# A change to a kernel

A Trainium2 kernel in raw Bass. Each change is traced through the code before it is run; then its result is given, and at the end why.

## The inputs

From the reference program:

~~~python
D_MODEL = 1024
BATCH = 1
SEQ = 256
DEPTH = 1
D_RNN = D_MODEL
N_RNN_BLOCKS = 8
RNN_BLOCK = D_RNN // N_RNN_BLOCKS
RNN_CONV_W = 4
LRU_C = 8.0
D_CONF = D_MODEL
CONF_CONV_W = 31
N_GROUPS = 4
EXPERTS_PER_GROUP = 8
N_EXPERTS = N_GROUPS * EXPERTS_PER_GROUP
TOP_K_IN_GROUP = 2
D_EXPERT = 256
RMS_EPS = 1e-6
LN_EPS = 1e-5
SPLITS = (D_RNN, 2 * D_RNN, 2 * D_RNN + D_CONF, 2 * D_RNN + 2 * D_CONF,
          2 * D_RNN + 2 * D_CONF + D_MODEL)
D_IN_PROJ = 2 * D_RNN + 2 * D_CONF + 2 * D_MODEL
kernel_name = "hawk_conformer_hmoe_block"
_drawn_inputs = setup_inputs
def setup_inputs(seed: int = 0) -> dict:
    key = jax.random.key(seed)
    ks = jax.random.split(key, 24)
    f32 = jnp.float32
    L = DEPTH
    def nrm(k, shape, scale):
        return jax.random.normal(k, shape, f32) * scale
    a0 = jax.random.uniform(ks[6], (L, D_RNN), f32, 0.9, 0.999)
    return {
        "x": jax.random.normal(ks[0], (BATCH, SEQ, D_MODEL), f32),
        "g_mix": 1.0 + nrm(ks[1], (L, D_MODEL), 0.01),
        "w_in": nrm(ks[2], (L, D_MODEL, D_IN_PROJ), D_MODEL ** -0.5),
        "rnn_conv_w": nrm(ks[3], (L, RNN_CONV_W, D_RNN), RNN_CONV_W ** -0.5),
        "rnn_conv_b": nrm(ks[4], (L, D_RNN), 0.01),
        "lru_w_r": nrm(ks[5], (L, N_RNN_BLOCKS, RNN_BLOCK, RNN_BLOCK), RNN_BLOCK ** -0.5),
        "lru_b_r": nrm(ks[7], (L, N_RNN_BLOCKS, RNN_BLOCK), 0.01),
        "lru_w_i": nrm(ks[8], (L, N_RNN_BLOCKS, RNN_BLOCK, RNN_BLOCK), RNN_BLOCK ** -0.5),
        "lru_b_i": nrm(ks[9], (L, N_RNN_BLOCKS, RNN_BLOCK), 0.01),
        "lru_a_param": jnp.log(a0) - jnp.log1p(-a0),
        "w_rnn_out": nrm(ks[10], (L, D_RNN, D_MODEL), D_RNN ** -0.5),
        "conf_conv_w": nrm(ks[11], (L, CONF_CONV_W, D_CONF), CONF_CONV_W ** -0.5),
        "conf_conv_b": nrm(ks[12], (L, D_CONF), 0.01),
        "conf_ln_g": 1.0 + nrm(ks[13], (L, D_CONF), 0.01),
        "conf_ln_b": nrm(ks[14], (L, D_CONF), 0.01),
        "w_conf_out": nrm(ks[15], (L, D_CONF, D_MODEL), D_CONF ** -0.5),
        "w_out": nrm(ks[16], (L, D_MODEL, D_MODEL), D_MODEL ** -0.5),
        "g_ffn": 1.0 + nrm(ks[17], (L, D_MODEL), 0.01),
        "w_group_router": nrm(ks[18], (L, D_MODEL, N_GROUPS), D_MODEL ** -0.5),
        "b_group_router": nrm(ks[19], (L, N_GROUPS), 0.01),
        "w_expert_router": nrm(ks[20], (L, D_MODEL, N_EXPERTS), D_MODEL ** -0.5),
        "b_expert_router": nrm(ks[21], (L, N_EXPERTS), 0.01),
        "w_gate": nrm(ks[22], (L, N_EXPERTS, D_MODEL, D_EXPERT), D_MODEL ** -0.5),
        "w_up": nrm(ks[23], (L, N_EXPERTS, D_MODEL, D_EXPERT), D_MODEL ** -0.5),
        "w_down": nrm(jax.random.fold_in(key, 99), (L, N_EXPERTS, D_EXPERT, D_MODEL), D_EXPERT ** -0.5),
        "g_final": 1.0 + nrm(jax.random.fold_in(key, 100), (D_MODEL,), 0.01),
    }
def setup_inputs(seed=0):
    import zlib
    import numpy as np
    out = dict(_drawn_inputs(seed))
    spreads = {}
    factors = {'g_mix': 12.03,
     'rnn_conv_b': 8.801,
     'lru_b_r': 36.98,
     'lru_b_i': 29.551,
     'conf_ln_g': 200.0,
     'conf_ln_b': 200.0,
     'b_group_router': 21.568,
     'b_expert_router': 64.0,
     'g_final': 181.31,
     'conf_conv_b': 8.0,
     'g_ffn': 8.0}
    for name, (base, spread) in spreads.items():
        noise = np.random.default_rng([zlib.crc32(name.encode()), seed]).standard_normal(out[name].shape)
        drawn = base * np.exp(spread * noise) if base else spread * noise
        out[name] = __import__('jax').numpy.asarray(drawn.astype(out[name].dtype))
    for name, factor in factors.items():
        out[name] = (out[name] * factor).astype(out[name].dtype)
    return out
~~~

## The kernel

This version passes the check below. Parts that the changes do not touch are left out, as marked.

~~~python
from contextlib import ExitStack
import concourse.bass as bass
from concourse import mybir
F32 = mybir.dt.float32
F32R = mybir.dt.float32r
BF16 = mybir.dt.bfloat16
I32 = mybir.dt.int32
ALU = mybir.AluOpType
ACT = mybir.ActivationFunctionType
ENG = mybir.EngineType
AX = mybir.AxisListType.X
P = 128
T = 256
TC = T // P
D = 1024
KC = D // P
CONVW = 31
RNNW = 4
LRU_C = 8.0
RMS_EPS = 1e-6
LN_EPS = 1e-5
NG = 4
NE = 32
PER_GROUP = NE // NG
FE = 256
FC = FE // P
SLOTS = 64
QUAD = 4
NQ = NE // QUAD
PANEL = 2048
PN = PANEL // KC
SEG = D // PN
NMIX = 9 * SEG
EXSLOTS = 3 * QUAD
K_CONF, K_RNN, K_GELU, K_SPLIT, K_WOUT = 0, 2 * SEG, 3 * SEG, 4 * SEG, 8 * SEG
HI_SLOT, MIX_SLOT = SEG, 2 * SEG
R_GMIX, R_RCB, R_RCW, R_BR, R_BI, R_A, R_CCB, R_LNG, R_LNB, R_GFFN, R_CCW = 0, 1, 2, 6, 7, 8, 9, 10, 11, 12, 13
NROW = R_CCW + CONVW
def bcast(ap, axis, n):
    shape = list(ap.shape)
    shape[axis] = n
    return ap.broadcast_to(shape)
def build(nc, x, g_mix, w_in, rnn_conv_w, rnn_conv_b, lru_w_r, lru_b_r, lru_w_i, lru_b_i, lru_a_param,
# ... lines 44 to 48 left out
    def sb(name, shape, dt=F32, where=None):
        return (where or stack).enter_context(nc.sbuf_tensor(name, shape, dt))
    def loop(engine, lo, hi):
        return nc.Fori(lo, hi, engines=(engine,), hint_back_edge=True)
    def sem(name):
        return stack.enter_context(nc.semaphore(name))
    with stack:
        with ExitStack() as alias:
            ring = sb("ring", [P, EXSLOTS, PANEL], F32, alias)
        ring_r = sb("ring_r", [P, EXSLOTS, PANEL], F32R)
        hres = sb("hres", [P, TC, D])
        actT = sb("actT", [P, KC, T])
        par = sb("par", [P, KC, NROW])
# ... lines 62 to 74 left out
        ssp = sb("ssp", [P, TC, SEG])
        u_hi = sb("u_hi", [P, KC, T], F32R, mixer_mem)
        u_lo = sb("u_lo", [P, KC, T], F32R, mixer_mem)
        MIXER = [("bufA", RNNW - 1), ("cpad", CONVW - 1), ("bufC", 0), ("bufG", 0), ("gateA", 0),
                 ("bufB", 0), ("bufD", 0), ("gateB", 0)]
        with ExitStack() as alias:
            bufA, cpad, bufC, bufG, gateA, bufB, bufD, gateB = (
                sb(name, [P, KC, T + pad], F32, alias) for name, pad in MIXER)
        bufA_r, cpad_r, bufC_r, bufG_r, gateA_r, _, _, _ = (
            sb(name + "_r", [P, KC, T + pad], F32R, mixer_mem) for name, pad in MIXER)
        vecs = bufB[0:NROW, 0:4, :].rearrange("p a b -> p (a b)")
        xn = bufD[:, :, :].rearrange("p (t a) b -> p t (a b)", t=TC)
# ... lines 87 to 89 left out
        lnw = sb("lnw", [P, 3, T], F32, mixer_mem)
        mixer_mem.close()
        moe_mem = stack
        xslot = sb("xslot", [P, KC, QUAD * SLOTS], F32, moe_mem)
        hn_hi = sb("hn_hi", [P, TC, D], F32R, moe_mem)
        hn_lo = sb("hn_lo", [P, TC, D], F32R, moe_mem)
        sel = sb("sel", [P, TC, QUAD * SLOTS], F32R, moe_mem)
# ... lines 97 to 109 left out
        ps = stack.enter_context(nc.psum_tensor("ps", [P, 8, 512], F32))
# ... lines 111 to 113 left out
        router_in = sem("router_in")
        gfin_in = sem("gfin_in")
        mixw_full = [sem(f"mixw_full{i}") for i in range(SEG)]
        ex_full = [sem(f"ex_full{i}") for i in range(EXSLOTS)]
        out_done = sem("out_done")
        gp_step = sem("gp_step")
        dve_step = sem("dve_step")
# ... lines 121 to 130 left out
        dve_split = sem("dve_split")
# ... lines 132 to 134 left out
        pe_chunk = sem("pe_chunk")
# ... lines 136 to 141 left out
        dve_conv = sem("dve_conv")
# ... lines 143 to 148 left out
        pe_wout = sem("pe_wout")
# ... lines 150 to 163 left out
        dve_comb = sem("dve_comb")
        dve_rankT = sem("dve_rankT")
        rounds_ready = sem("rounds_ready")
        rankq_in = sem("rankq_in")
# ... lines 168 to 173 left out
        pe_gu = sem("pe_gu")
# ... lines 175 to 180 left out
        pe_down = sem("pe_down")
# ... lines 182 to 189 left out
        def rows_by_chunk(w):
            return w.rearrange("(k p) n -> p k n", p=P)
        win_v = rows_by_chunk(w_in[0])
        tail_v = [rows_by_chunk(w[0]) for w in (w_rnn_out, w_conf_out, w_out)]
        SEG_RNN, SEG_GELU, SEG_CVAL, SEG_CGATE, SEG_GA, SEG_GB = range(6)
        def slot_kn(t, s):
            return t[:, s, :].rearrange("p (k n) -> p k n", k=KC)
        param_rows = [(R_GMIX, g_mix), (R_CCW, conf_conv_w[0]), (R_RCW, rnn_conv_w[0]), (R_RCB, rnn_conv_b),
                      (R_CCB, conf_conv_b), (R_GFFN, g_ffn),
# ... lines 199 to 203 left out
        def _(sp):
            for tc in range(TC):
                sp.dma_start(hres[:, tc, :], x_v[:, tc, :]).then_inc(x_in[tc], 16)
            for r, v in param_rows[:5]:
                sp.dma_start(vecs[r:r + v.shape[0], :], v).then_inc(vec_in, 16)
            def expert_panels(q, pair):
                for j in range(2):
                    e = q * QUAD + (2 * pair + j)
                    yield 6 * pair + 2 * j, w_gate, e
                    yield 6 * pair + 2 * j + 1, w_up, e
                for j in range(2):
                    yield 6 * pair + 4 + j, w_down, q * QUAD + (2 * pair + j)
            def load_expert(s, w, e):
                if w is w_down:
                    src = w[0, bass.ds(e, 1), :, :].rearrange("a (f p) n -> p (a f) n", p=P)
                    dst = ring[:, s, :].rearrange("p (f n) -> p f n", f=FC)
                else:
                    src = w[0, bass.ds(e, 1), :, :].rearrange("a (k p) n -> p (a k) n", p=P)
                    dst = slot_kn(ring, s)
                sp.dma_start(dst, src).then_inc(ex_full[s], 16)
            first = [p for pair in range(2) for p in expert_panels(0, pair)]
            order = [(seg, p) for p in range(SEG) for seg in (SEG_CVAL, SEG_CGATE)]
            order += [(seg, p) for seg in (SEG_RNN, SEG_GELU, SEG_GA, SEG_GB, 6, 7, 8) for p in range(SEG)]
            for k in range(NMIX):
                if k >= SEG:
                    sp.wait_ge(pe_chunk, KC + 2 * (k - SEG + 1))
                seg, p = order[k]
                if seg < 6:
                    src = win_v[:, :, seg * D + p * PN: seg * D + (p + 1) * PN]
                else:
                    src = tail_v[seg - 6][:, :, p * PN:(p + 1) * PN]
                sp.dma_start(slot_kn(ring, MIX_SLOT + k % SEG), src).then_inc(mixw_full[k % SEG], 16)
                if k >= K_RNN and k % 2 == 0 and first[0][0] < HI_SLOT:
                    load_expert(*first.pop(0))
            for s, w, e in sorted(first, key=lambda panel: panel[0]):
                if s < MIX_SLOT:
                    sp.wait_ge(pe_wout, 2 * (s - HI_SLOT + 1))
                load_expert(s, w, e)
            sp.wait_ge(dve_rankT, 1)
            for q in range(NQ):
                sp.dma_start(rank_q[:, q, :], rankT[q * QUAD:(q + 1) * QUAD, :]).then_inc(rankq_in, 16)
            sp.wait_ge(rounds_ready, 1)
            n_rounds = nc.values_load(rounds[0:1, 0:1], engines=[ENG.SP], min_val=1, max_val=4)
            with loop(ENG.SP, 1, n_rounds * NQ) as g:
                q = g % NQ
                for pair in range(2):
                    for k, (s, w, e) in enumerate(expert_panels(q, pair)):
                        if k == 0:
                            sp.wait_ge(pe_gu, (g - 1) * 2 + (pair + 1))
                        if k == 4:
                            sp.wait_ge(pe_down, (g - 1) * 2 + (pair + 2))
                        load_expert(s, w, e)
            for tc in range(TC):
                sp.wait_ge(dve_out, tc + 1)
                sp.dma_start(out_v[:, tc, :], hres[:, tc, :]).then_inc(out_done, 16)
            sp.wait_ge(out_done, 16 * TC)
        @block.gpsimd
        def _(gp):
# ... lines 262 to 268 left out
            def link(ins):
                n[0] += 1
                ins.then_inc(gp_step, 1)
                gp.wait_ge(gp_step, n[0])
# ... lines 273 to 298 left out
        def _(act):
# ... lines 300 to 313 left out
            def take_segment(seg, func, dst, before=None):
                base = KC + KC * seg
                with loop(ENG.Activation, 0, KC // 4) as i:
                    for b in range(4):
                        if before:
                            before(i * 4 + b)
                        act.wait_ge(pe_chunk, i * 4 + (base + b + 1))
                        act.activation(dst(i * 4 + b), ps[:, b, 0:T], func).then_inc(act_evac, 1)
            def take_conformer(lo, hi):
                with loop(ENG.Activation, lo, hi) as i:
                    for b in range(4):
                        act.wait_ge(pe_chunk, i * 4 + (KC + b + 1))
                        c = bass.ds(i * 2 + b % 2, 1)
                        d = cpad[:, c, CONVW - 1:] if b < 2 else gateA[:, c, :]
                        act.activation(d.rearrange("p a b -> p (a b)"), ps[:, b, 0:T],
                                       ACT.Identity if b < 2 else ACT.Sigmoid).then_inc(act_evac, 1)
            def weight_hi(n):
                act.wait_ge(mixw_full[n % SEG], 16 * ((K_SPLIT + n) // SEG + 1))
                if n >= SEG:
                    act.wait_ge(pe_chunk, KC + 2 * (K_SPLIT + n - SEG + 1))
                act.activation(ring_r[:, HI_SLOT + n % SEG, :], ring[:, MIX_SLOT + n % SEG, :], ACT.Copy
                               ).then_inc(act_whi, 1)
            def take_panel(k, func, dst, before=None):
                for m in (2 * k, 2 * k + 1):
                    c = m % KC
                    act.wait_ge(pe_chunk, KC + m + 1)
                    if before:
                        before(c)
                    act.activation(dst[:, c, 0:T], ps[:, m % 4, 0:T], func).then_inc(act_evac, 1)
            def take_ga(p):
                take_panel(K_SPLIT + p, ACT.Sigmoid, gateA, before=lambda c: act.wait_ge(dve_cmul, c + 1))
            def take_gb(p):
                take_panel(K_SPLIT + SEG + p, ACT.Sigmoid, gateB)
            def take_ya(p):
                take_panel(K_SPLIT + 2 * SEG + p, ACT.Identity, bufD)
# ... lines 349 to 361 left out
                act.activation((bufC, bufD)[w][:, c, :], ps[:, 4 + m % 4, 0:T], ACT.Sigmoid,
                               bias=par[:, c, row:row + 1]).then_inc(act_lru, 1)
            weight_hi(2)
            take_ga(0)
            act.wait_ge(dve_lsc, 1)
            act.wait_ge(act_lru, 2 * KC)
            act.wait_ge(dve_conv4, KC)
# ... lines 369 to 372 left out
                act.wait_ge(act_lru, 2 * KC + c + 1)
                act.activation(bufC[:, c, :], bufC[:, c, :], ACT.Exp, scale=lsc[:, 7, c:c + 1]
                               ).then_inc(act_lru, 1)
            weight_hi(3)
            take_ga(1)
            weight_hi(4)
            act.wait_ge(dve_lru, 1)
            act.wait_ge(act_lru, 4 * KC)
            act.activation(bufB[:, :, :], bufC[:, :, :], ACT.Square).then_inc(act_lru, 1)
            take_ga(2)
            weight_hi(5)
            act.wait_ge(dve_lru, 2)
            act.activation(bufA[:, :, 0:T], bufB[:, :, :], ACT.Sqrt, scale=-1.0).then_inc(act_lru, 1)
            take_ga(3)
            weight_hi(6)
            take_gb(0)
            act.wait_ge(dve_lru, 4)
            act.activation(bufA_r[:, :, 0:T], bufG[:, :, :], ACT.Copy).then_inc(act_split, 1)
            act.wait_ge(dve_cent, 1)
            act.activation(bufB[:, :, :], cpad[:, :, CONVW - 1:], ACT.Square).then_inc(act_sq, 1)
            weight_hi(7)
            take_gb(1)
# ... lines 395 to 408 left out
            act.wait_ge(act_silu, KC)
            act.activation(cpad_r[:, :, 0:T], bufC[:, :, :], ACT.Copy).then_inc(act_split, 1)
            weight_hi(12)
            take_ya(2)
# ... lines 413 to 421 left out
            def squares(p):
                for tc in range(TC):
                    act.wait_ge(dve_h, 2 * p + tc + 1)
                    act.activation(bufC[:, 2 * p + tc, :], hres[:, tc, p * PN:(p + 1) * PN], ACT.Square,
                                   accum_out=ssp[:, tc, p:p + 1]).then_inc(act_ssq, 1)
            def take_hT(p):
                for c in (2 * p, 2 * p + 1):
                    act.wait_ge(pe_hT, c + 1)
                    act.activation(actT[:, c, :], ps[:, c % 2, 0:T], ACT.Identity).then_inc(act_hT, 1)
# ... lines 431 to 449 left out
            def weighted_hi(pair, downs, weights):
                act.wait_ge(pe_down, downs)
                act.wait_ge(dve_ws, weights)
                act.activation(y_hi[:, :], ps[:, 6:8, :].rearrange("p a b -> p (a b)"), ACT.Copy,
                               scale=wslot[:, pair:pair + 1]).then_inc(act_yhi, 1)
# ... lines 455 to 478 left out
        def _(v):
            n = [0]
            def step(ins):
                n[0] += 1
                ins.then_inc(dve_step, 1)
                return n[0]
            def link(ins):
                v.wait_ge(dve_step, step(ins))
# ... lines 487 to 515 left out
            for c in range(KC):
                v.tensor_scalar(wrt[:, c, :], wrt[:, c, :], par[:, c, R_GFFN:R_GFFN + 1], None, ALU.mult
                                ).then_inc(dve_gw, 1)
            def conv(lo, hi, src, acc, dst, taps, w_row, b_row, before, done, halfway=None):
                per = 2 * (taps - 1)
                base = n[0] - lo * per
                with loop(ENG.DVE, lo, hi) as i:
                    before(i)
                    for k in range(taps):
                        if halfway and k == taps // 2:
                            halfway()
                        for j in range(2):
                            c = bass.ds(i * 2 + j, 1)
                            s = src[:, c, k:k + T].rearrange("p a b -> p (a b)")
                            a, d = (x(c, j).rearrange("p a b -> p (a b)") for x in (acc, dst))
                            w = par[:, c, w_row + k:w_row + k + 1].rearrange("p a b -> p (a b)")
                            if k == 0:
                                b = par[:, c, b_row:b_row + 1].rearrange("p a b -> p (a b)")
                                ins = v.tensor_scalar(a, s, w, b, ALU.mult, ALU.add)
                            else:
                                v.wait_ge(dve_step, i * per + (base + 2 * (k - 1) + j + 1))
                                ins = v.scalar_tensor_tensor(out=d if k == taps - 1 else a, in0=s, scalar=w,
                                                             in1=a, op0=ALU.mult, op1=ALU.add)
                            ins.then_inc(done if k == taps - 1 else dve_step, 1)
                n[0] += per * (hi - lo)
            def gated(i):
                v.wait_ge(act_evac, i * 4 + (KC + 4))
                for j in range(2):
                    cc = bass.ds(i * 2 + j, 1)
                    c = cpad[:, cc, CONVW - 1:].rearrange("p a b -> p (a b)")
                    v.tensor_tensor(c, c, gateA[:, cc, :].rearrange("p a b -> p (a b)"), ALU.mult
                                    ).then_inc(dve_cmul, 1)
                v.wait_ge(dve_cmul, i * 2 + 2)
            def conformer_conv(lo, hi, halfway=None):
                conv(lo, hi, cpad, lambda c, j: cacc[:, j:j + 1, :], lambda c, j: cpad[:, c, CONVW - 1:],
                     CONVW, R_CCW, R_CCB, gated, dve_conv, halfway)
            def weight_lo(n):
                v.wait_ge(act_whi, n + 1)
                v.tensor_tensor(ring_r[:, MIX_SLOT + n % SEG, :], ring[:, MIX_SLOT + n % SEG, :],
                                ring_r[:, HI_SLOT + n % SEG, :].bitcast(F32), ALU.subtract).then_inc(dve_wlo, 1)
            def operand_lo(count, lo, full, hi):
                v.wait_ge(act_split, count)
                v.tensor_tensor(lo, full, hi.bitcast(F32), ALU.subtract).then_inc(dve_split, 1)
            v.wait_ge(gp_step, 13)
            conformer_conv(0, 3)
            conv(0, KC // 2, bufA, lambda c, j: bufB[:, c, :], lambda c, j: bufB[:, c, :], RNNW, R_RCW, R_RCB,
                 lambda i: v.wait_ge(act_evac, i * 2 + (3 * KC + 2)), dve_conv4)
            operand_lo(1, u_lo[:, :, :], actT[:, :, :], u_hi[:, :, :])
            weight_lo(0)
            weight_lo(1)
            conformer_conv(3, 4, halfway=lambda: weight_lo(2))
            weight_lo(3)
            v.wait_ge(act_lru, 2 * KC)
            v.wait_ge(dve_conv4, KC)
            v.tensor_tensor(bufD[:, :, :], bufD[:, :, :], bufB[:, :, :], ALU.mult).then_inc(dve_lru, 1)
            weight_lo(4)
            v.wait_ge(act_lru, 4 * KC + 1)
            v.scalar_tensor_tensor(out=bufB[:, :, :], in0=bufB[:, :, :], scalar=1.0, in1=bufA[:, :, 0:T],
                                   op0=ALU.add, op1=ALU.mult).then_inc(dve_lru, 1)
            weight_lo(5)
            v.wait_ge(act_lru, 4 * KC + 2)
            v.tensor_tensor(bufD[:, :, :], bufD[:, :, :], bufA[:, :, 0:T], ALU.mult).then_inc(dve_lru, 1)
            v.wait_ge(dve_lru, 3)
            for c in range(KC):
# ... lines 580 to 582 left out
            v.wait_ge(act_evac, 5 * KC)
            v.tensor_tensor(bufG[:, :, :], bufG[:, :, :], bufB[:, :, :], ALU.mult).then_inc(dve_lru, 1)
            centred = cpad[:, :, CONVW - 1:]
            v.wait_ge(pe_sum, 1)
# ... lines 587 to 605 left out
            for p in range(SEG):
                weight_lo(3 * SEG + 2 + p)
                for c in (2 * p, 2 * p + 1):
                    v.wait_ge(pe_chunk, KC + 7 * KC + c + 1)
                    v.tensor_tensor(gateB[:, c, :], gateB[:, c, :], ps[:, c % 4, 0:T], ALU.mult).then_inc(dve_yb, 1)
                    v.wait_ge(dve_yb, 2 * c + 1)
                    v.tensor_tensor(gateA[:, c, :], gateA[:, c, :], gateB[:, c, :], ALU.add).then_inc(dve_yb, 1)
                for c in (2 * p, 2 * p + 1):
                    operand_lo(4 + c, gateA_r[:, c, :], gateA[:, c, :], bufA_r[:, c, 0:T])
# ... lines 615 to 627 left out
            def col(k):
                return stat[:, k:k + TC].rearrange("p (t a) -> p t a", a=1)
# ... lines 630 to 637 left out
            def first_of(dst, src, top, width, tmp):
                link(v.tensor_tensor(rt[:, tmp, :, 0:width], src, bcast(top, 2, width), ALU.is_equal))
                d = bcast(desc[:, 0:width].rearrange("p (a w) -> p a w", a=1), 1, TC)
                link(v.tensor_tensor(rt[:, tmp, :, 0:width], rt[:, tmp, :, 0:width], d, ALU.mult))
                link(v.tensor_reduce(stat[:, 14:16], rt[:, tmp, :, 0:width], AX, ALU.max))
                link(v.tensor_tensor(dst, rt[:, tmp, :, 0:width], bcast(col(14), 2, width), ALU.is_equal))
# ... lines 644 to 680 left out
            def fill_sel(q):
                for tc in range(TC):
                    ins = v.tensor_tensor(
                        sel[:, tc, :].rearrange("p (e s) -> p e s", s=SLOTS),
                        bcast(rank[:, tc, q].rearrange("p (e a) -> p e a", a=1), 2, SLOTS),
                        bcast(iota_s[:, :].rearrange("p (a s) -> p a s", a=1), 1, QUAD), ALU.is_equal)
                return ins
# ... lines 688 to 710 left out
            def weighted_lo(pair, yhis):
                v.wait_ge(act_yhi, yhis)
                v.scalar_tensor_tensor(out=y_lo[:, :], in0=ps[:, 6:8, :].rearrange("p a b -> p (a b)"),
                                       scalar=wslot[:, pair:pair + 1], in1=y_hi[:, :].bitcast(F32),
                                       op0=ALU.mult, op1=ALU.subtract).then_inc(dve_ylo, 1)
# ... lines 716 to 757 left out
        def _(pe):
# ... lines 759 to 765 left out
            for c in range(KC):
                if c >= 4:
                    pe.wait_ge(act_evac, c - 3)
                for tc in range(TC):
                    if c == 0:
                        pe.wait_ge(dve_xn, tc + 1)
                    last = pe.transpose(ps[:, c % 4, tc * P:(tc + 1) * P], xn[:, tc, c * P:(c + 1) * P],
                                        ident[:, :])
                last.then_inc(pe_chunk, 1)
            with loop(ENG.PE, 0, K_SPLIT // SEG) as s:
                for p in range(SEG):
                    pe.wait_ge(mixw_full[p], s * 16 + 16)
                    w = slot_kn(ring, MIX_SLOT + p)
                    for m in (2 * p, 2 * p + 1):
                        pe.wait_ge(act_evac, s * KC + max(KC + m - 3, KC))
                        for k in range(KC):
                            last = pe.matmul(ps[:, m % 4, 0:T], w[:, k, (m % 2) * P:(m % 2 + 1) * P],
                                             actT[:, k, :], start=(k == 0), stop=(k == KC - 1))
                        last.then_inc(pe_chunk, 1)
            pe.wait_ge(lruw_in, 32)
            for m in range(2 * KC):
# ... lines 787 to 790 left out
                    pe.wait_ge(act_lru, m - 3)
                pe.matmul(ps[:, 4 + m % 4, 0:T], lruw[:, w, c, :], bufB[:, c, :], start=True, stop=True
                          ).then_inc(pe_lru, 1)
            def split_products(dst, w_hi, w_lo, x_hi, x_lo):
                for k in range(KC):
                    pe.matmul(dst, w_hi(k), x_hi(k), start=(k == 0), stop=False)
                    pe.matmul(dst, w_hi(k), x_lo(k), start=False, stop=False)
                    last = pe.matmul(dst, w_lo(k), x_hi(k), start=False, stop=(k == KC - 1))
                return last
            def split_panel(n, x_hi, x_lo, before):
                pe.wait_ge(dve_wlo, n + 1)
                w_hi, w_lo = slot_kn(ring_r, HI_SLOT + n % SEG), slot_kn(ring_r, MIX_SLOT + n % SEG)
                for m in (2 * n, 2 * n + 1):
                    before(m)
                    cols = slice((m % 2) * P, (m % 2 + 1) * P)
                    split_products(ps[:, m % 4, 0:T], lambda k: w_hi[:, k, cols], lambda k: w_lo[:, k, cols],
                                   lambda k: x_hi[:, k, 0:T], lambda k: x_lo[:, k, 0:T]).then_inc(pe_chunk, 1)
            def channel_sums(src, bank):
                for c in range(KC):
                    last = pe.matmul(ps[:, bank, 0:T], ones[:, :], src[:, c, :], start=(c == 0), stop=(c == KC - 1))
                last.then_inc(pe_sum, 1)
            def evac_bank(m):
                pe.wait_ge(act_evac, KC + 2 * K_SPLIT + m - 3)
            pe.wait_ge(dve_split, 1)
            for n in range(2 * SEG):
                split_panel(n, u_hi, u_lo, evac_bank)
                if n == SEG - 1:
                    pe.wait_ge(dve_conv, KC)
                    channel_sums(cpad[:, :, CONVW - 1:], 4)
                if n == 2 * SEG - 2:
                    pe.wait_ge(act_sq, 1)
                    channel_sums(bufB, 5)
            pe.wait_ge(dve_split, 2)
            for n in range(2 * SEG, 3 * SEG):
                split_panel(n, bufA_r, bufG_r, evac_bank)
            pe.wait_ge(dve_split, 3)
            def yb_bank(m):
                m -= 6 * SEG
                if m < 4:
                    pe.wait_ge(act_evac, 8 * KC + m - 3)
                else:
                    pe.wait_ge(dve_yb, 2 * (m - 3) - 1)
            for n in range(3 * SEG, 4 * SEG):
                split_panel(n, cpad_r, bufC_r, yb_bank)
            def h_transposes(p):
                for c in (2 * p, 2 * p + 1):
                    if c >= 2:
                        pe.wait_ge(act_hT, c - 1)
                    for tc in range(TC):
                        pe.wait_ge(dve_h, 2 * p + tc + 1)
                        last = pe.transpose(ps[:, c % 2, tc * P:(tc + 1) * P], hres[:, tc, c * P:(c + 1) * P],
                                            ident[:, :])
                    last.then_inc(pe_hT, 1)
            def logits(p):
                for c in (2 * p, 2 * p + 1):
                    pe.wait_ge(act_hT, c + 1)
                    for tc in range(TC):
                        last = pe.matmul(ps[:, 2 + tc, 0:NG + NE], actT[:, c, tc * P:(tc + 1) * P], wrt[:, c, :],
                                         start=(c == 0), stop=(c == KC - 1))
                return last
            pe.wait_ge(dve_gw, KC)
            pe.wait_ge(dve_split, 3 + KC)
            for p in range(SEG):
                pe.wait_ge(dve_wlo, 4 * SEG + p + 1)
                w_hi, w_lo = slot_kn(ring_r, HI_SLOT + p), slot_kn(ring_r, MIX_SLOT + p)
                for tc in range(TC):
                    if p:
                        pe.wait_ge(dve_h, 2 * (p - 1) + tc + 1)
                    tok = slice(tc * P, (tc + 1) * P)
                    split_products(ps[:, 4 + tc, 0:PN], lambda k: bufA_r[:, k, tok], lambda k: gateA_r[:, k, tok],
                                   lambda k: w_hi[:, k, :], lambda k: w_lo[:, k, :]).then_inc(pe_wout, 1)
                if p >= 1:
                    h_transposes(p - 1)
                if p >= 2:
# ... lines 865 to 880 left out
            def scatter(pair, stop=False):
                for tc in range(TC):
                    for nn in range(2):
                        for y in (y_hi, y_lo):
                            last = pe.matmul(ps[:, 2 * tc + nn, :], selT[:, pair, tc * P:(tc + 1) * P],
                                             y[:, nn * 512:(nn + 1) * 512],
                                             start=False, stop=stop and y is y_lo, skip_group_check=True)
                last.then_inc(pe_scat, 1)
            pe.wait_ge(gp_step, 12)
            pe.wait_ge(dve_rankT, 1)
            for b in (0, 1, 2, 3, 6, 7):
                last = pe.matmul(ps[:, b, :], selT[:, 0, 0:P], selT[:, :, :].rearrange("p a t -> p (a t)"),
                                 start=True, stop=b >= 6, skip_group_check=True)
            last.then_inc(pe_down, 1)
            pe.wait_ge(dve_hn, TC)
            pe.wait_ge(rounds_ready, 1)
            n_rounds = nc.values_load(rounds[0:1, 0:1], engines=[ENG.PE], min_val=1, max_val=4)
            pe.wait_ge(dve_comb, 1)
            pe.wait_ge(rankq_in, 16 * NQ)
            with loop(ENG.PE, 0, n_rounds * NQ) as g:
                q = g % NQ
                pe.wait_ge(dve_sel, g + 1)
                for c in range(KC):
                    if c >= 2:
                        pe.wait_ge(act_xslot, g * KC + (c - 1))
                    for i, (part, tc) in enumerate([(a, b) for a in (hn_hi, hn_lo) for b in range(TC)]):
                        last = pe.matmul(ps[:, 4 + c % 2, 0:T], part[:, tc, c * P:(c + 1) * P],
                                         sel[:, tc, :], start=(i == 0), stop=(i == 2 * TC - 1))
                    last.then_inc(pe_gather, 1)
                for pair in range(2):
                    for s in range(6 * pair, 6 * pair + 4):
                        pe.wait_ge(ex_full[s], g * 16 + 16)
                    if pair == 0:
                        pe.wait_ge(act_xslot, g * KC + KC)
                    else:
                        pe.wait_ge(act_hidT, g * 2 + 1)
                    for k in range(KC):
                        for j in range(2):
                            s = 6 * pair + 2 * j
                            e = 2 * pair + j
                            w = ring[:, s:s + 2, k * FE:(k + 1) * FE]
                            last = pe.matmul(ps[SLOTS * j:SLOTS * (j + 1), 4, :],
                                             xslot[:, k, e * SLOTS:(e + 1) * SLOTS], w,
                                             start=(k == 0), stop=(k == KC - 1), skip_group_check=True)
                    last.then_inc(pe_gu, 1)
                    pe.wait_ge(dve_ylo, g * 2 + (pair + 1))
                    for tc in range(TC):
                        last = pe.matmul(ps[:, 6, 0:4], sel[:, tc, pair * P:(pair + 1) * P],
                                         comb_hl[:, tc, bass.ds(q * QUAD + 2 * pair, 2), :].rearrange("p a b -> p (a b)"),
# ... lines 930 to 932 left out
                        pe.wait_ge(dve_selT, g + 1)
                    scatter(1 - pair)
                    if pair == 0:
                        for a in range(2):
                            last = pe.matmul(ps[:, 5, a * T:(a + 1) * T], pair_row[:, a, :],
                                             rank_q[:, bass.ds(q, 1), :].rearrange("e a t -> e (a t)"),
                                             start=True, stop=True)
                        last.then_inc(pe_bc, 1)
                    pe.wait_ge(dve_hid, g * 2 + (pair + 1))
                    for f in range(FC):
                        last = pe.transpose(ps[:, 4, f * P:(f + 1) * P], hid[:, f * P:(f + 1) * P], ident[:, :])
                    last.then_inc(pe_hidT, 1)
                    pe.wait_ge(ex_full[6 * pair + 4], g * 16 + 16)
                    pe.wait_ge(ex_full[6 * pair + 5], g * 16 + 16)
                    pe.wait_ge(act_hidT, g * 2 + (pair + 1))
                    pe.wait_ge(dve_ws, g * 4 + (2 * pair + 3))
                    for nn in range(2):
                        for f in range(FC):
                            for j in range(2):
                                w = ring[:, 6 * pair + 4 + j, :].rearrange("p (f n) -> p f n", f=FC)
                                last = pe.matmul(ps[SLOTS * j:SLOTS * (j + 1), 6 + nn, :],
                                                 hidT[:, f, SLOTS * j:SLOTS * (j + 1)],
                                                 w[:, f, nn * 512:(nn + 1) * 512],
                                                 start=(f == 0), stop=(f == FC - 1), skip_group_check=True)
                    last.then_inc(pe_down, 1)
            pe.wait_ge(dve_ylo, n_rounds * (2 * NQ) + 1)
            scatter(1, stop=True)
_INS = ["x", "g_mix", "w_in", "rnn_conv_w", "rnn_conv_b", "lru_w_r", "lru_b_r", "lru_w_i", "lru_b_i",
        "lru_a_param", "w_rnn_out", "conf_conv_w", "conf_conv_b", "conf_ln_g", "conf_ln_b", "w_conf_out",
        "w_out", "g_ffn", "w_group_router", "b_group_router", "w_expert_router", "b_expert_router",
        "w_gate", "w_up", "w_down", "g_final"]
def kernel(**inputs):
# ... lines 965 to 969 left out
    for name in _INS:
        a = np.ascontiguousarray(inputs[name])
        arrays[f"in_{name}"] = a
        args.append(nc.dram_tensor(f"in_{name}", a.shape, mybir.dt.from_np(a.dtype), kind="ExternalInput").ap())
    shape = inputs["x"].shape
    out = nc.dram_tensor("out", shape, F32, kind="ExternalOutput").ap()
# ... lines 976 to 979 left out
~~~

## The check

Each version is built for the chip and then run in the instruction-level simulator with its race detector on. The run must end, and the outputs must be finite and agree with the reference within bounds. A version can fail by a data race, a semaphore race, a deadlock, NaN or inf, wrong values, a read of memory that it has not written, or a refusal by the build. The simulator fills memory that was never written with NaN and refuses most reads of bytes that still belong to an earlier tile.

## Change 1, to the kernel above

~~~diff
--- before.py
+++ after.py
@@ -31,7 +31,10 @@
 PN = PANEL // KC
 SEG = D // PN
 NMIX = 9 * SEG
-EXSLOTS = 3 * QUAD
+UNITS = 6
+RING = 8
+SPAN = 4
+LOW = 6
 K_CONF, K_RNN, K_GELU, K_SPLIT, K_WOUT = 0, 2 * SEG, 3 * SEG, 4 * SEG, 8 * SEG
 HI_SLOT, MIX_SLOT = SEG, 2 * SEG
 R_GMIX, R_RCB, R_RCW, R_BR, R_BI, R_A, R_CCB, R_LNG, R_LNB, R_GFFN, R_CCW = 0, 1, 2, 6, 7, 8, 9, 10, 11, 12, 13
@@ -54,8 +57,8 @@
         return stack.enter_context(nc.semaphore(name))
     with stack:
         with ExitStack() as alias:
-            ring = sb("ring", [P, EXSLOTS, PANEL], F32, alias)
-        ring_r = sb("ring_r", [P, EXSLOTS, PANEL], F32R)
+            ring = sb("ring", [P, 2 * LOW, PANEL], F32, alias)
+        ring_r = sb("ring_r", [P, 2 * LOW, PANEL], F32R)
         hres = sb("hres", [P, TC, D])
         actT = sb("actT", [P, KC, T])
         par = sb("par", [P, KC, NROW])
@@ -75,12 +78,12 @@
         ssp = sb("ssp", [P, TC, SEG])
         u_hi = sb("u_hi", [P, KC, T], F32R, mixer_mem)
         u_lo = sb("u_lo", [P, KC, T], F32R, mixer_mem)
-        MIXER = [("bufA", RNNW - 1), ("cpad", CONVW - 1), ("bufC", 0), ("bufG", 0), ("gateA", 0),
+        MIXER = [("bufG", 0), ("cpad", CONVW - 1), ("bufC", 0), ("bufA", RNNW - 1), ("gateA", 0),
                  ("bufB", 0), ("bufD", 0), ("gateB", 0)]
         with ExitStack() as alias:
-            bufA, cpad, bufC, bufG, gateA, bufB, bufD, gateB = (
+            bufG, cpad, bufC, bufA, gateA, bufB, bufD, gateB = (
                 sb(name, [P, KC, T + pad], F32, alias) for name, pad in MIXER)
-        bufA_r, cpad_r, bufC_r, bufG_r, gateA_r, _, _, _ = (
+        bufG_r, cpad_r, bufC_r, bufA_r, gateA_r, _, _, _ = (
             sb(name + "_r", [P, KC, T + pad], F32R, mixer_mem) for name, pad in MIXER)
         vecs = bufB[0:NROW, 0:4, :].rearrange("p a b -> p (a b)")
         xn = bufD[:, :, :].rearrange("p (t a) b -> p t (a b)", t=TC)
@@ -90,6 +93,7 @@
         lnw = sb("lnw", [P, 3, T], F32, mixer_mem)
         mixer_mem.close()
         moe_mem = stack
+        ring_high = sb("ring_high", [P, 2 * (RING - LOW), PANEL], F32, moe_mem)
         xslot = sb("xslot", [P, KC, QUAD * SLOTS], F32, moe_mem)
         hn_hi = sb("hn_hi", [P, TC, D], F32R, moe_mem)
         hn_lo = sb("hn_lo", [P, TC, D], F32R, moe_mem)
@@ -114,7 +118,7 @@
         router_in = sem("router_in")
         gfin_in = sem("gfin_in")
         mixw_full = [sem(f"mixw_full{i}") for i in range(SEG)]
-        ex_full = [sem(f"ex_full{i}") for i in range(EXSLOTS)]
+        ex_full = [sem(f"ex_full{i}") for i in range(RING)]
         out_done = sem("out_done")
         gp_step = sem("gp_step")
         dve_step = sem("dve_step")
@@ -192,6 +196,8 @@
         win_v = rows_by_chunk(w_in[0])
         tail_v = [rows_by_chunk(w[0]) for w in (w_rnn_out, w_conf_out, w_out)]
         SEG_RNN, SEG_GELU, SEG_CVAL, SEG_CGATE, SEG_GA, SEG_GB = range(6)
+        def unit(u):
+            return ring[:, 2 * u:2 * u + 2, :] if u < LOW else ring_high[:, 2 * (u - LOW):2 * (u - LOW) + 2, :]
         def slot_kn(t, s):
             return t[:, s, :].rearrange("p (k n) -> p k n", k=KC)
         param_rows = [(R_GMIX, g_mix), (R_CCW, conf_conv_w[0]), (R_RCW, rnn_conv_w[0]), (R_RCB, rnn_conv_b),
@@ -206,22 +212,25 @@
                 sp.dma_start(hres[:, tc, :], x_v[:, tc, :]).then_inc(x_in[tc], 16)
             for r, v in param_rows[:5]:
                 sp.dma_start(vecs[r:r + v.shape[0], :], v).then_inc(vec_in, 16)
-            def expert_panels(q, pair):
+            def load_unit(g, n):
+                pair, part = n % UNITS // 3, n % 3
+                dst = unit(n % RING)
                 for j in range(2):
-                    e = q * QUAD + (2 * pair + j)
-                    yield 6 * pair + 2 * j, w_gate, e
-                    yield 6 * pair + 2 * j + 1, w_up, e
-                for j in range(2):
-                    yield 6 * pair + 4 + j, w_down, q * QUAD + (2 * pair + j)
-            def load_expert(s, w, e):
-                if w is w_down:
-                    src = w[0, bass.ds(e, 1), :, :].rearrange("a (f p) n -> p (a f) n", p=P)
-                    dst = ring[:, s, :].rearrange("p (f n) -> p f n", f=FC)
+                    if part < 2:
+                        w, e = (w_gate, w_up)[j], g % NQ * QUAD + (2 * pair + part)
+                        src = w[0, bass.ds(e, 1), :, :].rearrange("a (k p) n -> p (a k) n", p=P)
+                        d = slot_kn(dst, j)
+                    else:
+                        e = g % NQ * QUAD + (2 * pair + j)
+                        src = w_down[0, bass.ds(e, 1), :, :].rearrange("a (f p) n -> p (a f) n", p=P)
+                        d = dst[:, j, :].rearrange("p (f n) -> p f n", f=FC)
+                    sp.dma_start(d, src).then_inc(ex_full[n % RING], 16)
+            def place_free(g, n):
+                pair, part = (n - RING) % UNITS // 3, (n - RING) % 3
+                if part < 2:
+                    sp.wait_ge(pe_gu, g * 2 + (pair + 1))
                 else:
-                    src = w[0, bass.ds(e, 1), :, :].rearrange("a (k p) n -> p (a k) n", p=P)
-                    dst = slot_kn(ring, s)
-                sp.dma_start(dst, src).then_inc(ex_full[s], 16)
-            first = [p for pair in range(2) for p in expert_panels(0, pair)]
+                    sp.wait_ge(pe_down, g * 2 + (pair + 2))
             order = [(seg, p) for p in range(SEG) for seg in (SEG_CVAL, SEG_CGATE)]
             order += [(seg, p) for seg in (SEG_RNN, SEG_GELU, SEG_GA, SEG_GB, 6, 7, 8) for p in range(SEG)]
             for k in range(NMIX):
@@ -233,26 +242,26 @@
                 else:
                     src = tail_v[seg - 6][:, :, p * PN:(p + 1) * PN]
                 sp.dma_start(slot_kn(ring, MIX_SLOT + k % SEG), src).then_inc(mixw_full[k % SEG], 16)
-                if k >= K_RNN and k % 2 == 0 and first[0][0] < HI_SLOT:
-                    load_expert(*first.pop(0))
-            for s, w, e in sorted(first, key=lambda panel: panel[0]):
-                if s < MIX_SLOT:
-                    sp.wait_ge(pe_wout, 2 * (s - HI_SLOT + 1))
-                load_expert(s, w, e)
+                if k in (K_RNN, K_RNN + SEG // 2):
+                    load_unit(0, (k - K_RNN) // 2)
+            sp.wait_ge(pe_chunk, KC + 8 * KC)
+            for n in range(LOW, RING):
+                load_unit(n // UNITS, n)
+            for n in range(HI_SLOT // 2, LOW):
+                sp.wait_ge(pe_wout, 2 * ((2 * n + 1) % SEG + 1))
+                load_unit(n // UNITS, n)
             sp.wait_ge(dve_rankT, 1)
             for q in range(NQ):
                 sp.dma_start(rank_q[:, q, :], rankT[q * QUAD:(q + 1) * QUAD, :]).then_inc(rankq_in, 16)
+            for n in range(RING, SPAN * UNITS):
+                place_free((n - RING) // UNITS, n)
+                load_unit(n // UNITS, n)
             sp.wait_ge(rounds_ready, 1)
             n_rounds = nc.values_load(rounds[0:1, 0:1], engines=[ENG.SP], min_val=1, max_val=4)
-            with loop(ENG.SP, 1, n_rounds * NQ) as g:
-                q = g % NQ
-                for pair in range(2):
-                    for k, (s, w, e) in enumerate(expert_panels(q, pair)):
-                        if k == 0:
-                            sp.wait_ge(pe_gu, (g - 1) * 2 + (pair + 1))
-                        if k == 4:
-                            sp.wait_ge(pe_down, (g - 1) * 2 + (pair + 2))
-                        load_expert(s, w, e)
+            with loop(ENG.SP, 1, n_rounds * (NQ // SPAN)) as i:
+                for n in range(SPAN * UNITS):
+                    place_free(i * SPAN + (n - RING) // UNITS, n + SPAN * UNITS)
+                    load_unit(i * SPAN + n // UNITS, n)
             for tc in range(TC):
                 sp.wait_ge(dve_out, tc + 1)
                 sp.dma_start(out_v[:, tc, :], hres[:, tc, :]).then_inc(out_done, 16)
@@ -362,6 +371,7 @@
                 act.activation((bufC, bufD)[w][:, c, :], ps[:, 4 + m % 4, 0:T], ACT.Sigmoid,
                                bias=par[:, c, row:row + 1]).then_inc(act_lru, 1)
             weight_hi(2)
+            weight_hi(3)
             take_ga(0)
             act.wait_ge(dve_lsc, 1)
             act.wait_ge(act_lru, 2 * KC)
@@ -373,7 +383,6 @@
                 act.wait_ge(act_lru, 2 * KC + c + 1)
                 act.activation(bufC[:, c, :], bufC[:, c, :], ACT.Exp, scale=lsc[:, 7, c:c + 1]
                                ).then_inc(act_lru, 1)
-            weight_hi(3)
             take_ga(1)
             weight_hi(4)
             act.wait_ge(dve_lru, 1)
@@ -516,14 +525,14 @@
             for c in range(KC):
                 v.tensor_scalar(wrt[:, c, :], wrt[:, c, :], par[:, c, R_GFFN:R_GFFN + 1], None, ALU.mult
                                 ).then_inc(dve_gw, 1)
-            def conv(lo, hi, src, acc, dst, taps, w_row, b_row, before, done, halfway=None):
+            def conv(lo, hi, src, acc, dst, taps, w_row, b_row, before, done, between={}):
                 per = 2 * (taps - 1)
                 base = n[0] - lo * per
                 with loop(ENG.DVE, lo, hi) as i:
                     before(i)
                     for k in range(taps):
-                        if halfway and k == taps // 2:
-                            halfway()
+                        if k in between:
+                            between[k]()
                         for j in range(2):
                             c = bass.ds(i * 2 + j, 1)
                             s = src[:, c, k:k + T].rearrange("p a b -> p (a b)")
@@ -546,9 +555,9 @@
                     v.tensor_tensor(c, c, gateA[:, cc, :].rearrange("p a b -> p (a b)"), ALU.mult
                                     ).then_inc(dve_cmul, 1)
                 v.wait_ge(dve_cmul, i * 2 + 2)
-            def conformer_conv(lo, hi, halfway=None):
+            def conformer_conv(lo, hi, between={}):
                 conv(lo, hi, cpad, lambda c, j: cacc[:, j:j + 1, :], lambda c, j: cpad[:, c, CONVW - 1:],
-                     CONVW, R_CCW, R_CCB, gated, dve_conv, halfway)
+                     CONVW, R_CCW, R_CCB, gated, dve_conv, between)
             def weight_lo(n):
                 v.wait_ge(act_whi, n + 1)
                 v.tensor_tensor(ring_r[:, MIX_SLOT + n % SEG, :], ring[:, MIX_SLOT + n % SEG, :],
@@ -563,12 +572,11 @@
             operand_lo(1, u_lo[:, :, :], actT[:, :, :], u_hi[:, :, :])
             weight_lo(0)
             weight_lo(1)
-            conformer_conv(3, 4, halfway=lambda: weight_lo(2))
-            weight_lo(3)
+            conformer_conv(3, 4, between={8: lambda: weight_lo(2), 20: lambda: weight_lo(3)})
+            weight_lo(4)
             v.wait_ge(act_lru, 2 * KC)
             v.wait_ge(dve_conv4, KC)
             v.tensor_tensor(bufD[:, :, :], bufD[:, :, :], bufB[:, :, :], ALU.mult).then_inc(dve_lru, 1)
-            weight_lo(4)
             v.wait_ge(act_lru, 4 * KC + 1)
             v.scalar_tensor_tensor(out=bufB[:, :, :], in0=bufB[:, :, :], scalar=1.0, in1=bufA[:, :, 0:T],
                                    op0=ALU.add, op1=ALU.mult).then_inc(dve_lru, 1)
@@ -791,8 +799,10 @@
                     pe.wait_ge(act_lru, m - 3)
                 pe.matmul(ps[:, 4 + m % 4, 0:T], lruw[:, w, c, :], bufB[:, c, :], start=True, stop=True
                           ).then_inc(pe_lru, 1)
-            def split_products(dst, w_hi, w_lo, x_hi, x_lo):
+            def split_products(dst, w_hi, w_lo, x_hi, x_lo, before=None):
                 for k in range(KC):
+                    if before:
+                        before(k)
                     pe.matmul(dst, w_hi(k), x_hi(k), start=(k == 0), stop=False)
                     pe.matmul(dst, w_hi(k), x_lo(k), start=False, stop=False)
                     last = pe.matmul(dst, w_lo(k), x_hi(k), start=False, stop=(k == KC - 1))
@@ -814,7 +824,7 @@
             pe.wait_ge(dve_split, 1)
             for n in range(2 * SEG):
                 split_panel(n, u_hi, u_lo, evac_bank)
-                if n == SEG - 1:
+                if n == SEG:
                     pe.wait_ge(dve_conv, KC)
                     channel_sums(cpad[:, :, CONVW - 1:], 4)
                 if n == 2 * SEG - 2:
@@ -849,7 +859,6 @@
                                          start=(c == 0), stop=(c == KC - 1))
                 return last
             pe.wait_ge(dve_gw, KC)
-            pe.wait_ge(dve_split, 3 + KC)
             for p in range(SEG):
                 pe.wait_ge(dve_wlo, 4 * SEG + p + 1)
                 w_hi, w_lo = slot_kn(ring_r, HI_SLOT + p), slot_kn(ring_r, MIX_SLOT + p)
@@ -858,7 +867,9 @@
                         pe.wait_ge(dve_h, 2 * (p - 1) + tc + 1)
                     tok = slice(tc * P, (tc + 1) * P)
                     split_products(ps[:, 4 + tc, 0:PN], lambda k: bufA_r[:, k, tok], lambda k: gateA_r[:, k, tok],
-                                   lambda k: w_hi[:, k, :], lambda k: w_lo[:, k, :]).then_inc(pe_wout, 1)
+                                   lambda k: w_hi[:, k, :], lambda k: w_lo[:, k, :],
+                                   before=(lambda k: pe.wait_ge(dve_split, 3 + k + 1)) if p == tc == 0 else None
+                                   ).then_inc(pe_wout, 1)
                 if p >= 1:
                     h_transposes(p - 1)
                 if p >= 2:
@@ -895,34 +906,37 @@
             pe.wait_ge(dve_hn, TC)
             pe.wait_ge(rounds_ready, 1)
             n_rounds = nc.values_load(rounds[0:1, 0:1], engines=[ENG.PE], min_val=1, max_val=4)
-            pe.wait_ge(dve_comb, 1)
-            pe.wait_ge(rankq_in, 16 * NQ)
-            with loop(ENG.PE, 0, n_rounds * NQ) as g:
+            def mixture_step(i, u):
+                g = i * SPAN + u
                 q = g % NQ
+                def wait_unit(n):
+                    n += u * UNITS
+                    pe.wait_ge(ex_full[n % RING], i * (32 * SPAN * UNITS // RING) + 32 * (n // RING + 1))
+                    return unit(n % RING)
                 pe.wait_ge(dve_sel, g + 1)
                 for c in range(KC):
                     if c >= 2:
                         pe.wait_ge(act_xslot, g * KC + (c - 1))
-                    for i, (part, tc) in enumerate([(a, b) for a in (hn_hi, hn_lo) for b in range(TC)]):
+                    for t, (part, tc) in enumerate([(a, b) for a in (hn_hi, hn_lo) for b in range(TC)]):
                         last = pe.matmul(ps[:, 4 + c % 2, 0:T], part[:, tc, c * P:(c + 1) * P],
-                                         sel[:, tc, :], start=(i == 0), stop=(i == 2 * TC - 1))
+                                         sel[:, tc, :], start=(t == 0), stop=(t == 2 * TC - 1))
                     last.then_inc(pe_gather, 1)
                 for pair in range(2):
-                    for s in range(6 * pair, 6 * pair + 4):
-                        pe.wait_ge(ex_full[s], g * 16 + 16)
+                    gate_up = [wait_unit(3 * pair + j) for j in range(2)]
                     if pair == 0:
                         pe.wait_ge(act_xslot, g * KC + KC)
                     else:
                         pe.wait_ge(act_hidT, g * 2 + 1)
                     for k in range(KC):
                         for j in range(2):
-                            s = 6 * pair + 2 * j
                             e = 2 * pair + j
-                            w = ring[:, s:s + 2, k * FE:(k + 1) * FE]
+                            w = gate_up[j][:, :, k * FE:(k + 1) * FE]
                             last = pe.matmul(ps[SLOTS * j:SLOTS * (j + 1), 4, :],
                                              xslot[:, k, e * SLOTS:(e + 1) * SLOTS], w,
                                              start=(k == 0), stop=(k == KC - 1), skip_group_check=True)
                     last.then_inc(pe_gu, 1)
+                    if pair == 0:
+                        pe.wait_ge(dve_comb, 1)
                     pe.wait_ge(dve_ylo, g * 2 + (pair + 1))
                     for tc in range(TC):
                         last = pe.matmul(ps[:, 6, 0:4], sel[:, tc, pair * P:(pair + 1) * P],
@@ -933,6 +947,7 @@
                         pe.wait_ge(dve_selT, g + 1)
                     scatter(1 - pair)
                     if pair == 0:
+                        pe.wait_ge(rankq_in, 16 * NQ)
                         for a in range(2):
                             last = pe.matmul(ps[:, 5, a * T:(a + 1) * T], pair_row[:, a, :],
                                              rank_q[:, bass.ds(q, 1), :].rearrange("e a t -> e (a t)"),
@@ -942,19 +957,21 @@
                     for f in range(FC):
                         last = pe.transpose(ps[:, 4, f * P:(f + 1) * P], hid[:, f * P:(f + 1) * P], ident[:, :])
                     last.then_inc(pe_hidT, 1)
-                    pe.wait_ge(ex_full[6 * pair + 4], g * 16 + 16)
-                    pe.wait_ge(ex_full[6 * pair + 5], g * 16 + 16)
+                    down = wait_unit(3 * pair + 2)
                     pe.wait_ge(act_hidT, g * 2 + (pair + 1))
                     pe.wait_ge(dve_ws, g * 4 + (2 * pair + 3))
                     for nn in range(2):
                         for f in range(FC):
                             for j in range(2):
-                                w = ring[:, 6 * pair + 4 + j, :].rearrange("p (f n) -> p f n", f=FC)
+                                w = down[:, j, :].rearrange("p (f n) -> p f n", f=FC)
                                 last = pe.matmul(ps[SLOTS * j:SLOTS * (j + 1), 6 + nn, :],
                                                  hidT[:, f, SLOTS * j:SLOTS * (j + 1)],
                                                  w[:, f, nn * 512:(nn + 1) * 512],
                                                  start=(f == 0), stop=(f == FC - 1), skip_group_check=True)
                     last.then_inc(pe_down, 1)
+            with loop(ENG.PE, 0, n_rounds * (NQ // SPAN)) as i:
+                for u in range(SPAN):
+                    mixture_step(i, u)
             pe.wait_ge(dve_ylo, n_rounds * (2 * NQ) + 1)
             scatter(1, stop=True)
 _INS = ["x", "g_mix", "w_in", "rnn_conv_w", "rnn_conv_b", "lru_w_r", "lru_b_r", "lru_w_i", "lru_b_i",
~~~

### Trace

1. Hunks in order.
   - Constants: EXSLOTS goes; UNITS=6, RING=8, SPAN=4, LOW=6 come.
   - `ring`/`ring_r` keep 2*LOW = 12 slots.
   - MIXER order swaps bufA and bufG.
   - `ring_high` [P,4,2048] is added as the first MoE tensor.
   - `ex_full` shrinks from 12 semaphores to 8. `unit(u)` is added.
   - SP: `load_unit`, `place_free`, two early units, units 6 and 7 after pe_chunk, units 2..5 after pe_wout, units 8..23 unrolled, then a loop of 24 units.
   - ACT: `weight_hi(3)` moves before `take_ga(0)`.
   - DVE: `between` hooks at taps 8 and 20; weight_lo(3) goes inside the conv and weight_lo(4) before the bufD product.
   - PE: a `before` hook in split_products; the first channel sum moves to n == SEG; dve_split waits go per k; dve_comb and rankq_in waits move into the step; the MoE loop is unrolled by 4.

2. Layout. Per partition from the mixer base: u_hi 0-8192, u_lo to 16384, bufG to 24576, cpad (8*286*4=9152) to 33728, bufC to 41920, bufA (8288) to 50208, gateA to 58400, bufB to 66592, then bufD and gateB. `ring_high` takes 4*8192=32768, so 0-32768: u_hi, u_lo, bufG and most of cpad. It stays clear of bufC, which `squares` still writes late, and of bufA_r/gateA_r, which w_out reads. The swap of names in MIXER matches both unpackings, position by position.

3. Is the load into ring_high early? It follows `sp.wait_ge(pe_chunk, KC + 8 * KC)` = 72. PE increments are 8 transposes, 16 plain panels*2=32 and 16 split panels*2=32, total 72. The last is panel 15, reading cpad_r and bufC_r. Matmuls complete in program order. u_hi/u_lo reads ended at n=7 and bufG_r at n=11. DVE's read of cpad_r for the bufC_r residue precedes dve_split 3, which PE awaited. Lines 587-605 are left out; in the printed lines nothing uses these bytes later.

4. The shifted MoE tensors: xslot 32768-40960 over cpad tail and bufC; hn_hi 40960-49152 over bufC chunk 7 and bufA; hn_lo 49152-57344 over bufA and gateA; sel to 59392 over gateA and bufB. Could hn_hi be written while PE reads bufA_r? h exists only after pe_wout and the norm needs every act_ssq, so both PE reads and ACT's scratch writes lie behind it. The writers, and the tensors of lines 97-109 that also shift by 32 KiB, are left out. The space total cannot be formed.

5. Early units. SEG=4, K_RNN=8. k=8 gives n=0; k=10 gives n=1: slots 0..3, which the mixer never uses (HI is 4..7, MIX 8..11). Units 6, 7 call load_unit(1,6) and (1,7): pair 0, parts 0 and 1 of step 1. Unit 2 waits 2*((5%4)+1)=4, slots 4,5, w_out panels 0,1 finished. Unit 3: 7%4=3, wait 8. Unit 4: 9%4=1, wait 4, slots 8,9. Unit 5: wait 8. pe_wout rises by two per panel, so each wait covers HI or MIX of both panels.

6. Unrolled refills. n=8: place_free(0,8), pair 0 part 0, pe_gu>=1. n=10: unit 2 is w_down, pe_down>=2, of which 1 is the zeroing increment. n=11: pe_gu>=2. n=14 frees unit 6, g=1: pe_gu>=3. n=23 frees unit 15: g=2, 15%6=3, pair 1 part 0, pe_gu>=6. All match.

7. The SP loop, i=1, n=0: global unit 24 replaces 16. (0-8)//6=-2, g=2; place_free gets n=24, (16)%6//3=1, 16%3=1: pe_gu>=6. Unit 16 = 2*6+4, pair 1 part 1, correct. n=8: g=4, 24%6=0, pe_gu>=9; unit 24 is step 4, pair 0. n=23: g=i*4+2, unit 39=6*6+3, pe_gu>=14. Slot n%8 holds since 24%8=0. The last trip, i=2*n_rounds-1, ends at unit 48*n_rounds-1. That equals 8*n_rounds steps*6, so nothing is overloaded. Its `e` is `g % NQ * QUAD + ...`, at most 7*4+3=31.

8. PE counts: ex_full[n%8] >= i*96 + 32*(n//8+1). One unit is two DMAs of 16. Could the next fill of the slot meet a wait? The Trainium skill's DMA page warns that in-flight DMAs sharing a semaphore can satisfy a partial count. Here the wait wants both complete, and the next pair is issued only after `place_free`, behind pe_gu/pe_down of the use that followed that wait. Middle: i=1,u=2,n=12+2=14: slot 6, 96+64=160. Unit 38 is the fifth fill of slot 6 (6,14,22,30,38): 5*32=160. Exact.

9. Does SP's unrolled part before `rounds_ready` deadlock? It waits on pe_gu and pe_down; for step 0 PE needs rounds_ready from DVE, units 0..5 and rank_q, all issued earlier, and for the later steps units that SP has issued by then, since `place_free` for unit n waits for the use of unit n-8. DVE does not wait on SP for more. SP then reads rounds after the fact. No cycle.

10. Operands: `gate_up[j][:, :, k*FE:(k+1)*FE]` is [P,2,256] as before; slot_kn uses PN=256=FE. `down[:, j, :]` gives f=2, n=1024. They are legal.

11. ACT/DVE reorder. weight_hi(3) needs mixw_full[3]>=80, k=19, gated by pe_chunk 40, all plain panels; no ga dependence. weight_lo(3) within conv(3,4), one trip, waits act_whi 4: reachable after the LRU sigmoids, whose dve_conv4 is finished. Its increment is on dve_wlo, so the conv's dve_step counts hold.

12. weight_lo(4) now precedes dve_lru 1. ACT reaches weight_hi(4) through take_ga(0), the Exps, take_ga(1). Do these need dve_lru 1? The printed wait for it stands after weight_hi(4); lines 369-372 are left out. take_ga(1) needs panel 1 only, and weight_hi(4) needs pe_chunk 42, panel 0. MIX slot 0 is free then.

13. Channel sum at n=4: panel 4 needs dve_wlo 5, given after conv(3,4), and evac_bank(9) = act_evac 46, take_ga(2). take_ga(2) waits dve_lru 1, which follows weight_lo(4), and Square; reachable. DVE's pe_sum wait follows weight_lo(5) and dve_lru 4, whose ACT needs (Sqrt) precede take_ga(3). No cycle. Bank 4's last LRU read precedes take_ga(2) in ACT's FIFO.

14. Removed `dve_split, 3 + KC`: at p=tc=0 each k waits 3+k+1. DVE produces c ascending and waits act_split 4+c, so bufA_r[k] is covered too. Later tc and p follow the full wait. dve_wlo 17 comes from weight_lo(16) at p=2; chunks 6,7 need pe_chunk up to 72, already issued by PE. Bank 4 was last read for the LN sums, before dve_split 3.

15. dve_comb and rankq_in: comb_hl is first read by the bank 6 matmul after the pair-0 wait; rank_q by the pair_row matmul after its wait. Gather and gate/up use hn, sel, xslot and the expert units, neither comb_hl nor rank_q; dve_hn and dve_sel are waited for before the gather. Whether the comb computation touches banks 4/5 is in left-out lines; its inputs look like SBUF statistics.

16. Weighing: no fault in the printed lines. The riskiest access is the DMA of units 6 and 7 into ring_high over the mixer buffers; `sp.wait_ge(pe_chunk, KC + 8 * KC)` closes it. What remains is the unseen tail of the MoE tensors, shifted 32 KiB (space or an early writer). The forecast is a pass.

Verdict before the run: it passes the check (chance of passing: 80 in 100).

### Result

The version passed the check.

## Why change 1 passed

A near version deadlocked:

~~~text
DeadlockException: Deadlock detected!
simulate(): machine quiescent with 10 timeline(s) still parked — deadlock:
  Core 0: PE waits for SP, SP waits for PE.
  The program has branches, so an instruction said to be still to come may never run.
  Core 0: PE is stuck at I-4137 (EventSemaphore, just before kernel.py:934): ex_full0 (Sem110) is 32 and must be >= 320. SP I-158 (DMACopy, kernel.py:227) would add 16, but SP is stuck at it; 9 more instructions would add to it.
[cut]
~~~

From that version to this one:

~~~diff
--- before.py
+++ after.py
@@ -918,7 +918,7 @@
                     if c >= 2:
                         pe.wait_ge(act_xslot, g * KC + (c - 1))
-                    for i, (part, tc) in enumerate([(a, b) for a in (hn_hi, hn_lo) for b in range(TC)]):
+                    for t, (part, tc) in enumerate([(a, b) for a in (hn_hi, hn_lo) for b in range(TC)]):
                         last = pe.matmul(ps[:, 4 + c % 2, 0:T], part[:, tc, c * P:(c + 1) * P],
-                                         sel[:, tc, :], start=(i == 0), stop=(i == 2 * TC - 1))
+                                         sel[:, tc, :], start=(t == 0), stop=(t == 2 * TC - 1))
                     last.then_inc(pe_gather, 1)
                 for pair in range(2):
~~~

The easiest break is the PE's wait count in `mixture_step(i, u)`. `wait_unit` is a closure over `i`, and it computes `i * (32 * SPAN * UNITS // RING) + 32 * (n // RING + 1)`, which is `i * 96 + 32 * (n // RING + 1)`. It is called after the gather loop. This version writes `for t, (part, tc) in enumerate(...)`, so `i` is still the hardware loop's value.

The near version wrote `for i, ...` over four items. That left `i` as the Python integer 3 when `gate_up` was built. The first wait, with u = 0 and n = 0, became 3 * 96 + 32 = 320, the figure in the message. `ex_full0` stood at 32, exactly one unit of two DMAs and the right demand for trip 0. PE therefore never raised `pe_gu` in the loop, and SP, which refills only behind `place_free`, waited for PE. The message names the PE/SP pair. That SP's first block was `place_free` for unit 8 is likely.

The kernel before the change also rebound `i`, but its hardware loop variable was `g` and its waits used `g * 16 + 16`, so nothing read the rebound name. The rule is Python scoping, from the code. `g` was safe even in the near version, because it is computed before the gather.

The trace in hindsight. Step 8 decided it: its count of 96 per trip and its example of 160 for unit 38 recount correctly, as do the refill waits in steps 6 and 7. There is an omission: the rename from `i` to `t` is absent from step 1, and step 8 takes `i` as the trip number without checking that nothing between the top of `mixture_step` and `wait_unit` rebinds it. That was the nearest fault. Steps 3, 4, 12 and 15 rest partly on left-out lines. The pass settles for the simulator the doubts about space, the shifted MoE tensors, the ACT/DVE order and the later `dve_comb` wait. It settles nothing about the chip.

To carry over. When a loop body becomes a function with a closure that reads a loop variable, check every inner `for` between its binding and the closure's call for the same name, then compute the first wait with the value it really holds.
